# A change to a kernel

A Trainium2 kernel in raw Bass. Each change is traced through the code before it is run; then its result is given, and at the end why.

## The inputs

From the reference program:

~~~python
D_MODEL = 1024
BATCH = 1
SEQ = 512
DEPTH = 2
DA_HEADS = 4
DA_QK_DIM = 64
DA_V_DIM = 2 * DA_QK_DIM
DA_QK_WIDTH = DA_HEADS * 2 * DA_QK_DIM
DA_WIDTH = DA_HEADS * DA_V_DIM
ROPE_THETA = 500000.0
ROT_DIM = DA_QK_DIM // 4
Q_BLOCK = 128
HG_HEADS = 4
HG_K_DIM = 128
HG_V_DIM = 128
HG_K_WIDTH = HG_HEADS * HG_K_DIM
HG_V_WIDTH = HG_HEADS * HG_V_DIM
HG_CHUNK = 64
FFN_HIDDEN = -(-8 * D_MODEL // (3 * 256)) * 256
NORM_EPS = 1e-6
IN_SIZES = (DA_QK_WIDTH, DA_QK_WIDTH, DA_WIDTH,
            HG_K_WIDTH, HG_K_WIDTH, HG_K_WIDTH, HG_V_WIDTH, HG_V_WIDTH,
            D_MODEL, D_MODEL)
IN_WIDTH = sum(IN_SIZES)
D_MIX = D_MODEL
HEAD_DIM = 64
D_SC = D_MIX // 4
D_ATT = D_MIX // 2
D_CC = D_MIX // 4
N_Q_HEADS = D_ATT // HEAD_DIM
N_KV_HEADS = 2
GQA_GROUP = N_Q_HEADS // N_KV_HEADS
SC_WIDTH = 3
CC_WIDTH = 31
WINDOW = 128
BLOCK = 128
ROPE_THETA_2 = 10000.0
D_FF = 2816
LN_EPS = 1e-5
ALPHA = (2.0 * DEPTH) ** 0.25
BETA = (8.0 * DEPTH) ** -0.25
def setup_inputs(seed=0):
    out = dict(first_inputs(seed))
    for name, value in second_inputs(seed + 1).items():
        if name != "x":
            out[name + "_2"] = value
    return out
def setup_inputs(seed=0):
    import zlib
    import numpy as np
    out = dict(_drawn_inputs(seed))
    spreads = {}
    factors = {'da_norm': 4.342,
     'hg_norm': 6.102,
     'ffn_norm': 2.739,
     'attn_sink_2': 8.0,
     'cc_conv_b_2': 8.0,
     'cc_ln_g_2': 8.0,
     'cc_ln_b_2': 8.0}
    for name, (base, spread) in spreads.items():
        noise = np.random.default_rng([zlib.crc32(name.encode()), seed]).standard_normal(out[name].shape)
        drawn = base * np.exp(spread * noise) if base else spread * noise
        out[name] = __import__('jax').numpy.asarray(drawn.astype(out[name].dtype))
    for name, factor in factors.items():
        out[name] = (out[name] * factor).astype(out[name].dtype)
    return out
~~~

## The kernel

This version passes the check below. Parts that the changes do not touch are left out, as marked.

~~~python
import itertools
import math
from contextlib import ExitStack
import numpy as np
import concourse.bass as bass
from concourse import mybir
F32 = mybir.dt.float32
F32R = mybir.dt.float32r
U8 = mybir.dt.uint8
I32 = mybir.dt.int32
ALU = mybir.AluOpType
ACT = mybir.ActivationFunctionType
# ... lines 13 to 16 left out
DEPTH = 2
KT = D_MODEL // P
FF = 2816
FT = FF // P
CHUNK = 8
DOWN_ROWS = FT - CHUNK
DOWN_ORDER = (4, 5, 6, 7, 0, 1, 2, 3)
# ... lines 24 to 35 left out
N_PROJ, N_AB, N_WO, N_GU, N_DOWN = 48, 8, 8, 2 * FT, FT
CH1 = N_PROJ + N_AB + N_WO + N_GU + N_DOWN
CENTRED = (0, 1, 2, 5, 3, 4, 6, 7)
# ... lines 39 to 59 left out
T2_SB, T2_SC, T2_SH, T2_Q, T2_K, T2_V, T2_CA, T2_CG = 0, 2, 4, 6, 10, 11, 12, 14
CC_TAPS = 31
IN_TILES = (12, 14, 13, 15, 6, 10, 11, 7, 8, 2, 4, 9, 3, 5, 0, 1)
N_FIRST = 7
# ... lines 64 to 72 left out
C_AN, C_FN, C_DN, C_HN, C_LBF, C_LBB, C_LAM, C_LI, C_OLI = 0, 8, 16, 20, 24, 28, 32, 36, 37
C_FIN = 38
# ... lines 75 to 84 left out
def row(t, i):
    if isinstance(i, int):
        return t[:, i, :]
    return t[:, bass.ds(i, 1), :].rearrange("p a b -> p (a b)")
# ... lines 89 to 98 left out
def build(nc, a_parked, a_x, a_wts, a_par1, a_par2, a_pos, a_c1, a_m1, a_c2, a_out):
    ctx = ExitStack()
    with ctx:
# ... lines 102 to 111 left out
        h_hi = place("h_hi", [P, KT, SEQ], F32R)
        h_lo = place("h_lo", [P, KT, SEQ], F32R)
        raw = place("raw", [P, 2, CHUNK * P])
        w_hi = place("w_hi", [P, 2, CHUNK, P], F32R)
        w_lo = place("w_lo", [P, 2, CHUNK, P], F32R)
        m_base = offset[0]
        M = place("M", [P, 48, SEQ])
# ... lines 119 to 131 left out
        small = place("small", [P, 72])
# ... lines 133 to 154 left out
        stg = [tmp(f"stg{i}", 20 + i) for i in range(4)]
        mask_in = tmp("mask_in", 24, 2)
        squared = [tmp(f"squared{i}", 20 + i) for i in range(KT)]
        mu, mu_sq = tmp("mu", 28), tmp("mu_sq", 29)
# ... lines 159 to 181 left out
        PAD = CC_TAPS // 2
        up = tmp2("cc_padded", [P, 2, SEQ + 2 * PAD])
# ... lines 184 to 192 left out
        pe2 = [[tmp2(f"window_exps{j}{i}", [P, 3 * P + 1]) for i in range(2)] for j in range(2)]
        pT2 = [[tmp2(f"window_pT{j}{i}", [P, 3 * P]) for i in range(2)] for j in range(2)]
        cc = tmp2("cc_out", [P, 2, SEQ])
        high2 = (small[:, 0:2], small[:, 2:4])
# ... lines 197 to 203 stand in the diff
        ps += [ctx.enter_context(nc.psum_tensor(f"ps{i}", [P, SEQ], F32)) for i in range(5, 8)]
        rt = tmp("rt0", 26), tmp("rt1", 29)
        def view(t, off, *dims):
            ap = t[:]
# ... lines 208 to 218 left out
        def sem(name):
            return ctx.enter_context(nc.semaphore(name))
# ... lines 221 to 227 left out
        s_wlo = sem("w_lo_ready")
        s_used = sem("chunk_used")
        s_bank = sem("bank_taken")
# ... lines 231 to 233 left out
        s_xp = sem("x_before_ln_ready")
# ... lines 235 to 318 left out
        s_xc = sem("x_centered")
        s_xn = sem("x_normalized")
        s_fhi = sem("centred_hi_ready")
        s_flo = sem("centred_lo_ready")
# ... lines 323 to 328 stand in the diff
        q_vTp = sem("v2_transposed")
        q_vT = sem("v2_T_ready")
        q_qsw = sem("q_partner_ready")
        q_q = sem("q_rotated_ready")
# ... lines 333 to 354 left out
        def layer1(L):
# ... lines 356 to 358 left out
            gu = wo + N_WO // 2
# ... lines 360 to 395 left out
        def _(eng):
# ... lines 397 to 403 left out
            def split_hi(pair, s):
                eng.wait_ge(s_raw[s], (pair + 1) * 16)
                eng.wait_ge(s_used, pair * 2 + s + 1)
                act(w_hi[:, s].rearrange("p a b -> p (a b)"), raw[:, s, :], ACT.Copy).then_inc(s_whi, 1)
# ... lines 408 to 411 left out
            def split_chunk(c):
                split_hi(c // 2, c % 2)
            def h_hi_of(version, i, k, gain):
                eng.wait_ge(s_xr, 8 * version + i + 1)
                act(h_hi[:, k, :], x[:, k, :], ACT.Copy, scale=gain(k)).then_inc(s_hhi, 1)
# ... lines 417 to 435 left out
            def gate_up(pair0, f, scaled, folded=None):
                def turn(j, splits=(0, 1), folded=None):
                    for t in range(2):
                        pair = pair0 + j * 2 + t
                        n = f * FT + j * 2 + t
                        for s in splits if t == 0 else (0, 1):
                            split_hi(pair + 1, s)
                        if scaled:
                            eng.wait_ge(s_tg, n + 1)
                            act(stg[t][:], stg[t][:], ACT.Silu).then_inc(s_silu, 1)
                        elif folded is not None and t == 0:
                            eng.wait_ge(s_fg, folded + 1)
                            act(stg[0][:], stg[0][:], ACT.Silu, bias=folded_sums[:, 1:2]).then_inc(s_silu, 1)
                        else:
                            eng.wait_ge(s_used, pair * 2 + 3)
                            act(stg[t][:], ps[2 * t][:], ACT.Silu).then_inc(s_silu, 1)
# ... lines 452 to 458 stand in the diff
            eng.wait_ge(s_first, 48)
            eng.wait_ge(s_pre, 1)
            act(small[:, 16:32], small[:, 0:16], ACT.Exp).then_inc(s_sin, 1)
# ... lines 462 to 464 left out
            act(sin1[:], stg[2][:], ACT.Sin)
            act(cos1[:], stg[3][:], ACT.Sin).then_inc(s_sin, 1)
            eng.preload_act_table_set("natural_log_exp_and_others")
            eng.wait_ge(s_x, 16)
            for L in range(DEPTH):
# ... lines 470 to 477 left out
                act(small[:, 36:38], ps[6][:, 0:2], ACT.Exp).then_inc(s_lame, 1)
# ... lines 479 to 497 left out
                def rstd_from(bank, out, done):
                    act(out[:], bank[:], ACT.Ln, bias=epsc[:, 0:1], scale=1.0 / P)
                    eng.drain()
                    act(out[:], out[:], ACT.Exp, scale=-0.5).then_inc(done, 1)
# ... lines 502 to 621 left out
                def merge(j, end):
                    for s in range(2):
# ... lines 624 to 629 left out
                        act(row(mg_hi, j * 2 + s), stg[s][:], ACT.Copy).then_inc(s_hhi, 1)
                eng.wait_ge(s_bank, L * N_PROJ + N_PROJ + 2)
# ... lines 632 to 640 left out
                g0, c0 = (C_FIN, 0) if L == DEPTH - 1 else (C_AN, L + 1)
# ... lines 642 to 647 left out
            def layer_norm(i, L, c0, order):
                n = 3 * L + i
                to_matmul = n < 3 * DEPTH - 1
                def centred(q):
                    k = order[CENTRED[q]]
                    square(s_xc, n * KT + q + 1, q, k)
                    if to_matmul:
                        act(h_hi[:, k, :], x[:, k, :], ACT.Copy, scale=par(par2, L, C2_G[i] + k)).then_inc(s_fhi, 1)
                for j in range(KT - 1):
                    split_chunk(c0 + j + 2)
                    for q in {4: range(3), 5: range(3, 6), 6: (6,)}.get(j, ()):
                        centred(q)
                centred(7)
                split_chunk(c0 + 9)
                eng.wait_ge(s_mu, n + 1)
                act(mu[:], ps[5][:], ACT.Copy, scale=1.0 / D_MODEL).then_inc(s_mus, 1)
                eng.drain()
                act(mu_sq[:], mu[:], ACT.Square).then_inc(s_musq, 1)
                eng.wait_ge(s_var, n + 1)
                act(lnt[:], lnt[:], ACT.Ln, bias=epsc[:, 4:5])
                eng.drain()
                act(ps[4][:], lnt[:], ACT.Exp, scale=-0.5).then_inc(s_rstd, 1)
                for j in range(KT + 1):
                    if j < KT:
                        k = order[j]
                        eng.wait_ge(s_xn, n * KT + j + 1)
                        act(x[:, k, :], x[:, k, :], ACT.Identity, scale=par(par2, L, C2_G[i] + k),
# ... lines 675 to 689 stand in the diff
                if L == 0:
                    statistics(4, p_gu1)
                gate_up(p_gu1, 2 + 2 * L, L == 0, 1 if L else None)
                split_pairs(p_down1, DOWN_ROWS // 2)
# ... lines 694 to 703 stand in the diff
                    eng.wait_ge(q_nm, P0 + p + 1)
                    eng.wait_ge(q_sk, L * QB + p // QB + 1)
                    if p >= 2:
                        eng.wait_ge(q_tp, P0 + p - 1)
                    f0, f1 = frame(qb)
                    at = 3 * P - (f1 - f0)
                    for i in range(2):
                        act(pe2[j][i][:, at:], scored[j][i][:, at:], ACT.Exp, bias=bias2[j][:, i:i + 1],
# ... lines 712 to 724 left out
                    for i in range(2):
                        last = act(pT2[j][i][:, f0:f1], ps[(5, 2)[i]][:, f0:f1], ACT.Copy)
                    last.then_inc(q_pT, 1)
                def mixed_hi(k, src):
# ... lines 729 to 735 stand in the diff
                for p in range(PAIRS + 1):
                    for n in chunks_done_before(p):
                        split_chunk(in0 + n + 2)
                        take(n)
# ... lines 740 to 764 left out
                for i in range(2):
                    eng.wait_ge(q_ccn, L * 2 + i + 1)
                    act(cc[:, i, :], cc[:, i, :], ACT.Silu, scale=par(par2, L, C2_CG + i),
                        bias=par(par2, L, C2_CLB + i))
# ... lines 769 to 778 left out
        def _(eng):
# ... lines 780 to 830 left out
            def layer_norm(i, L, order):
                n = 3 * L + i
                for j in range(1, 4):
                    eng.wait_ge(s_xp, n * 5 + j + 1)
                    eng.drain()
                    last = eng.tensor_tensor(sq[0][:], x[:, order[0], :] if j == 1 else sq[0][:], x[:, order[j], :],
                                             ALU.add)
                last.then_inc(s_xs, 1)
                add_squares(5 + n, 1, 6)
                eng.wait_ge(s_xc, n * KT + 6)
                eng.tensor_tensor(sq[1][:], x[:, order[4], :], x[:, order[5], :], ALU.add)
                eng.wait_ge(s_xc, n * KT + 7)
                eng.drain()
                eng.tensor_tensor(sq[1][:], sq[1][:], x[:, order[6], :], ALU.add).then_inc(s_q, 1)
                add_squares(5 + n, 6, 7).then_inc(s_sqp, 1)
                eng.wait_ge(s_mus, n + 1)
                if n < 3 * DEPTH - 1:
                    eng.wait_ge(s_flo, n * KT + KT)
                for j in range(2, KT):
                    eng.tensor_tensor(x[:, order[j], :], x[:, order[j], :], mu[:], ALU.subtract).then_inc(s_xm, 1)
# ... lines 851 to 863 left out
        def _(eng):
            tt, ts, stt = eng.tensor_tensor, eng.tensor_scalar, eng.scalar_tensor_tensor
            for s in (s_wlo, s_used, s_bank, s_pair, s_ab):
                eng.sem_inc(s, 2)
            def split_lo(pair, s):
                eng.wait_ge(s_whi, pair * 2 + s + 1)
                tt(w_lo[:, s].rearrange("p a b -> p (a b)"), raw[:, s, :],
                   w_hi[:, s].rearrange("p a b -> p (a b)").bitcast(F32), ALU.subtract).then_inc(s_wlo, 1)
            def split_chunk(c):
                split_lo(c // 2, c % 2)
            def h_lo_of(hv, i, k, gain):
                eng.wait_ge(s_hhi, 8 * hv + i + 1)
                stt(h_lo[:, k, :], x[:, k, :], gain(k), h_hi[:, k, :].bitcast(F32),
                    ALU.mult, ALU.subtract).then_inc(s_hlo, 1)
            def next_stage(c0, order, bank, hv, gain):
                for i, k in enumerate(order):
                    eng.wait_ge(s_used, c0 + i + 3)
                    tt(x[:, k, :], x[:, k, :], bank(k)[:], ALU.add).then_inc(s_xr, 1)
                    split_chunk(c0 + i + 2)
                    h_lo_of(hv, i, k, gain)
            def down_rows(pair0):
                with eng.Fori(0, DOWN_ROWS // 2) as j:
                    for s in range(2):
# ... lines 887 to 897 stand in the diff
                        eng.wait_ge(s_rstd, n_rstd)
                        tt(stg[t][:], ps[2 * t][:], rstd[:], ALU.mult).then_inc(s_tg, 1)
                        tt(stg[2 + t][:], ps[2 * t + 1][:], rstd[:], ALU.mult).then_inc(s_pair, 1)
# ... lines 901 to 907 stand in the diff
                        eng.sem_inc(s_pair, 1)
                    eng.wait_ge(s_hidh, n + 1)
# ... lines 910 to 916 stand in the diff
                    turn(j, 1)
            def x_lo(hv, i, k):
                eng.wait_ge(s_hhi, 8 * hv + i + 1)
                tt(h_lo[:, k, :], x[:, k, :], h_hi[:, k, :].bitcast(F32), ALU.subtract).then_inc(s_hlo, 1)
            eng.wait_ge(s_first, 48)
            tt(small[:, 16:24], par1[:, 0, C_LBF:C_LBF + 8], par1[:, 1, C_LBF:C_LBF + 8], ALU.max)
            eng.drain()
            tt(small[:, 0:8], par1[:, 0, C_LBF:C_LBF + 8], small[:, 16:24], ALU.subtract)
            tt(small[:, 8:16], par1[:, 1, C_LBF:C_LBF + 8], small[:, 16:24], ALU.subtract)
# ... lines 926 to 969 left out
            for L in range(DEPTH):
# ... lines 971 to 1090 left out
                for h in range(HEADS):
# ... lines 1092 to 1212 left out
                    stt(stg[0][:], sc[:, 0, :], par(par1, L, C_DN + h), lnt[:], ALU.mult, ALU.mult).then_inc(s_ot, 1)
# ... lines 1214 to 1220 left out
                    tt(row(oa_lo, h), stg[0][:], row(oa_hi, h).bitcast(F32), ALU.subtract).then_inc(s_olo, 1)
# ... lines 1222 to 1228 left out
                with eng.Fori(0, N_AB // 2) as j:
                    for s in range(2):
                        n = j * 2 + s
                        eng.wait_ge(s_used, (p_ab + j) * 2 + s + 3)
                        eng.wait_ge(s_msig, L * KT + n + 1)
                        tt(stg[s][:], ps[2 * s][:], row(M, j + T_GATES[s]), ALU.mult)
                        tt(stg[2 + s][:], ps[2 * s + 1][:], row(M, j + T_GATES[2 + s]), ALU.mult).then_inc(s_ab, 1)
                        split_lo(p_ab + j + 1, s)
                        eng.drain()
                        tt(stg[s][:], stg[s][:], stg[2 + s][:], ALU.add).then_inc(s_m, 1)
                        eng.wait_ge(s_hhi, (3 * L + 1) * KT + n + 1)
                        tt(row(mg_lo, n), stg[s][:], row(mg_hi, n).bitcast(F32), ALU.subtract).then_inc(s_hlo, 1)
                next_stage(p_wo * 2, IN_ORDER, lambda k: ps[k % 2], 3 * L + 2, lambda k: par(par1, L, C_FN + k))
                gate_up(p_gu, L, 2 * L + 2)
# ... lines 1243 to 1251 stand in the diff
                def centred_lo(q):
                    if to_matmul:
                        k = order[CENTRED[q]]
                        eng.wait_ge(s_fhi, n * KT + q + 1)
                        stt(h_lo[:, k, :], x[:, k, :], par(par2, L, C2_G[i] + k), h_hi[:, k, :].bitcast(F32), ALU.mult,
                            ALU.subtract).then_inc(s_flo, 1)
                def take_mean(j):
                    k = order[j]
# ... lines 1260 to 1271 stand in the diff
                    if j >= 5:
                        eng.drain()
                    eng.wait_ge(s_used, c0 + j + 3)
                    evacuate(k).then_inc(s_xp if j < 5 else s_xc, 1)
                    if j == 4:
# ... lines 1277 to 1279 left out
                        centre(0).then_inc(s_xc, 1)
                        centre(1).then_inc(s_xc, 1)
                    elif j == 5:
                        centre(6)
                        centre(3).then_inc(s_xc, 1)
                        centre(4).then_inc(s_xc, 1)
                    if j < KT - 1:
                        split_chunk(c0 + j + 2)
                    if j == 4:
                        centre(2).then_inc(s_xc, 1)
# ... lines 1290 to 1306 left out
                stt(lnt[:], ps[7][:], 1.0 / D_MODEL, mu_sq[:], ALU.mult, ALU.subtract).then_inc(s_var, 1)
                split_chunk(c0 + 9)
                eng.drain()
                eng.wait_ge(s_rstd, 6 + n)
                for j in range(KT + 2):
                    if j < KT:
                        k = order[j]
                        if j >= 2:
                            eng.wait_ge(s_xm, n * 6 + j - 1)
# ... lines 1316 to 1334 stand in the diff
                    for _ in range(n):
                        i, t = divmod(next(taps), CC_TAPS)
                        if i == 2:
                            return
                        y = cc[:, i, :]
                        shifted = up[:, i, t:t + SEQ]
                        w = par(par2, L, i * CC_TAPS + C2_CW + t)
                        if t == 0:
                            ts(y, shifted, w, par(par2, L, C2_CB + i), ALU.mult, ALU.add)
                        else:
                            eng.drain()
                            last = stt(y, shifted, w, y, ALU.mult, ALU.add)
                            if t == CC_TAPS - 1:
                                last.then_inc(q_ccb, 1)
                def gated(i):
                    eng.wait_ge(s_bank, bank0 + 2 * i + 4)
# ... lines 1351 to 1356 left out
                def short_input(i):
                    eng.wait_ge(s_bank, bank0 + IN_TILES.index(T2_SH + i) + 3)
# ... lines 1359 to 1365 left out
                def short_output(i):
                    eng.drain()
                    eng.wait_ge(s_bank, bank0 + IN_TILES.index(T2_SB + i) + 3)
                    tt(ysc[:, i, :], ysc[:, i, :], row(M, T2_SB + i), ALU.mult).then_inc(q_y, 1)
                def mixed_lo(k, src):
                    eng.wait_ge(q_mhi, L * KT + MIX_ORDER.index(k) + 1)
                    tt(mixed[:, MIXED[k][1], :], src, mixed[:, MIXED[k][0], :].bitcast(F32),
                       ALU.subtract).then_inc(q_mlo, 1)
                def rotate_k(g):
# ... lines 1375 to 1378 left out
                    tt(kk2[:, g, :], kk2[:, g, :], ktmp[:, g, :], ALU.add).then_inc(q_q, 1)
                def rotate_q(t):
# ... lines 1381 to 1384 left out
                    tt(q2[t % 2][:], q2[t % 2][:], qtmp[:], ALU.add).then_inc(q_q, 1)
                def masked_max(p):
# ... lines 1387 to 1389 left out
                    for i in range(2):
                        eng.tensor_tensor_reduce(held(scored[j][i], p % QB), sc[:, i, f0:f1], band[:, f0:f1], DA_SCALE,
                                                 -3.0e38, ALU.add, ALU.max, high2[j][:, i:i + 1])
                    eng.drain()
                    stt(bias2[j], high2[j], -1.0, sinks2[:, 2 * t:2 * t + 2], ALU.mult, ALU.min).then_inc(q_nm, 1)
                def inverses(p):
                    eng.wait_ge(q_p, 2 * (P0 + p + 1))
                    eng.reciprocal(sums2[p % 2], sums2[p % 2]).then_inc(q_rc, 1)
                for a, b in ((0, PAD), (PAD + SEQ, SEQ + 2 * PAD)):
                    eng.memset(up[:, :, a:b], 0.0)
# ... lines 1400 to 1406 stand in the diff
                convolve(4)
                split_chunk(in0 + 5)
                gated(1)
                convolve(4)
                split_chunk(in0 + 6)
# ... lines 1412 to 1414 left out
                split_chunk(in0 + 7)
# ... lines 1416 to 1419 left out
                for p in range(PAIRS + 1):
# ... lines 1421 to 1437 left out
                    if p == 15:
# ... lines 1439 to 1442 left out
                        for i in range(2):
                            stt(cc[:, i, :], ps[6][:], -1.0 / 256, cc[:, i, :], ALU.mult, ALU.add).then_inc(q_ccx, 1)
# ... lines 1445 to 1454 left out
                for i in range(2):
                    mixed_lo(6 + i, cc[:, i, :])
                mixed_lo(5, ps[7][:])
# ... lines 1458 to 1468 stand in the diff
            def three(out, s, b, hi, lo, start, stop):
                mm(out, w_hi[:, s, b, :], hi, start=start, stop=False, skip_group_check=True)
                mm(out, w_hi[:, s, b, :], lo, start=False, stop=False, skip_group_check=True)
                return mm(out, w_lo[:, s, b, :], hi, start=False, stop=stop, skip_group_check=True)
            def chunk(out, s, k0=0, n=CHUNK, b0=0, hi=h_hi, lo=h_lo):
                for k in range(n):
                    last = three(out, s, b0 + k, hi[:, k0 + k, :], lo[:, k0 + k, :], k == 0, k == n - 1)
                return last
            def first_pair(pair0, banks, split0, order, bank_free, sums, sums_after=0):
                for s in range(2):
                    eng.wait_ge(s_wlo, pair0 * 2 + s + 3)
# ... lines 1480 to 1484 left out
                    last.then_inc(s_used, 1)
                    if s == sums_after:
                        sums()
            def paced(c, banks, split0, order, lag):
                for i in range(KT + lag):
                    for d, j in ((0, i), (1, i - lag)):
                        if not 0 <= j < KT:
                            continue
                        s = (c + d) % 2
                        if j == 0:
                            eng.wait_ge(s_wlo, c + d + 3)
                        if d == 0:
                            eng.wait_ge(s_hlo, split0 + j + 1)
                        k = order[j]
                        last = three(banks[d][:], s, k, h_hi[:, k, :], h_lo[:, k, :], j == 0, j == KT - 1)
                        if j == KT - 1:
                            last.then_inc(s_used, 1)
            def stats(n):
                eng.wait_ge(s_sqp, n + 1)
                mm(ps[7][:], ones[:], squared[0][:], start=True, stop=False)
                eng.wait_ge(s_sq, n * KT + KT)
                mm(ps[7][:], ones[:], squared[KT - 1][:], start=False, stop=True).then_inc(s_squ, 1)
            def gate_up(pair0, f, first, folded=False):
                def turn(j, t):
                    pair = pair0 + j * 2 + t
                    eng.wait_ge(s_pair, f * FT + j * 2 + t + 1)
                    for s in range(2):
                        eng.wait_ge(s_wlo, pair * 2 + s + 3)
# ... lines 1513 to 1522 stand in the diff
                    turn(j, 1)
            def down(pair0, f, before=None):
                eng.wait_ge(s_pair, FT * (f + 1) + 1)
                def turn(j, first):
                    for s in range(2):
                        eng.wait_ge(s_wlo, (pair0 + j) * 2 + s + 3)
                        hi, lo = row(hid_hi, j * 2 + s), row(hid_lo, j * 2 + s)
                        for n in DOWN_ORDER:
                            if first and s == 0 and n == 2:
                                eng.wait_ge(s_pair, FT * (f + 1) + 2)
                            last = three(ps[n][:], s, n, hi, lo, first and s == 0, False)
                        last.then_inc(s_used, 1)
# ... lines 1535 to 1539 left out
                for i, n in enumerate(DOWN_ORDER):
                    s = i % 2
                    eng.wait_ge(s_wlo, pair0 * 2 + DOWN_ROWS + i + 3)
# ... lines 1543 to 1547 left out
                    last.then_inc(s_used, 1)
# ... lines 1549 to 1553 left out
            for L in range(DEPTH):
# ... lines 1555 to 1560 left out
                mm(ps[6][:, 0:2], ones[:], small[:, 34:36], start=True, stop=True).then_inc(s_lamp, 1)
                for s in range(2):
                    eng.wait_ge(s_wlo, (p_proj + 1) * 2 + s + 3)
                    chunk(ps[2 + s][:], s).then_inc(s_used, 1)
                def swap(h):
                    hh = L * HEADS + h
                    eng.wait_ge(s_bank, projected(L, h, T_K))
# ... lines 1568 to 1583 left out
                for h in range(HEADS):
# ... lines 1585 to 1598 left out
                    def scores(qb):
                        if qb:
                            eng.wait_ge(s_p, hh * 8 + 2 * qb)
                        for i in range(2):
                            lo = 64 * i
# ... lines 1604 to 1611 left out
                    def products(bank, y, xx):
                        for c in range(QB):
                            cs = slice(c * P, (c + 1) * P)
                            last = mm(bank[:, cs], y[:, cs], xx[:, cs], start=(c == 0), stop=(c == QB - 1),
                                      skip_group_check=True)
# ... lines 1617 to 1717 left out
                for s in range(2):
                    eng.wait_ge(s_wlo, p_ab * 2 + s + 3)
                    eng.wait_ge(s_ab, L * N_AB + s + 1)
                    eng.wait_ge(s_bank, L * N_PROJ + N_PROJ + 1)
# ... lines 1722 to 1725 left out
                for s in range(2):
                    chunk(ps[2 * s + 1][:], s, n=4, b0=4, hi=ob_hi, lo=ob_lo).then_inc(s_used, 1)
                with eng.Fori(1, N_AB // 2) as j:
                    for s in range(2):
                        eng.wait_ge(s_wlo, (p_ab + j) * 2 + s + 3)
                        eng.wait_ge(s_ab, L * N_AB + j * 2 + s + 1)
                        chunk(ps[2 * s][:], s, n=4, b0=0, hi=oa_hi, lo=oa_lo)
                        chunk(ps[2 * s + 1][:], s, n=4, b0=4, hi=ob_hi, lo=ob_lo).then_inc(s_used, 1)
                merged0 = 8 * (3 * L + 1)
                for n in range(N_WO):
                    s = n % 2
                    eng.wait_ge(s_wlo, p_wo * 2 + n + 3)
# ... lines 1738 to 1745 left out
                    last.then_inc(s_used, 1)
# ... lines 1747 to 1751 left out
            def centre_sum(n):
                eng.wait_ge(s_xs, n + 1)
                mm(ps[4][:], ones[:], sq[0][:], start=True, stop=True).then_inc(s_cs, 1)
            def sums(n, last_tile):
                eng.wait_ge(s_q, n + 1)
                mm(ps[5][:], ones[:], sq[1][:], start=True, stop=False)
# ... lines 1758 to 1789 stand in the diff
                p_gu1, p_down1, p_in, p_out, p_gu2, p_down2 = layer2(L)
                h1 = 8 * (6 + 3 * L)
                def folded_gate_up(i, l, pair0, h, f, order):
# ... lines 1793 to 1806 stand in the diff
                    gate_up(p_gu1, 2 + 2 * L,
                            lambda: first_pair(p_gu1, ps[0:2], h1, DOWN_ORDER, down_bank, lambda: stats(4)))
                down(p_down1, 2 + 2 * L, lambda b: before_ln(0, b, p_in * 2))
# ... lines 1810 to 1816 stand in the diff
                        eng.wait_ge(s_bank, bank0 + n - 1)
                    chunk(ps[n if n < 4 else n % 2][:], n % 2).then_inc(s_used, 1)
                def partner_of_q(t):
                    eng.wait_ge(s_bank, bank0 + IN_TILES.index(T2_Q + t) + 3)
                    if t >= 2:
                        eng.wait_ge(q_mlo, L * KT + t - 1)
                    mm(ps[6 + t % 2][:], moves2[:, 0, :], row(M, T2_Q + t), start=True, stop=True).then_inc(q_qsw, 1)
                def copies_of_k():
                    eng.wait_ge(s_bank, bank0 + IN_TILES.index(T2_K) + 3)
# ... lines 1826 to 1832 stand in the diff
                n = N_FIRST - 1
                eng.wait_ge(s_wlo, in0 + n + 3)
                eng.wait_ge(s_bank, bank0 + n + 1)
                for k in range(KT):
                    if k == 2:
                        copies_of_k()
                    last = three(ps[n % 2][:], n % 2, k, h_hi[:, k, :], h_lo[:, k, :], k == 0, k == KT - 1)
                last.then_inc(s_used, 1)
                filled = itertools.count()
                def fill(steps):
                    for _ in range(steps):
# ... lines 1844 to 1846 left out
                        if k == 0:
                            eng.wait_ge(s_wlo, in0 + n + 3)
                            eng.wait_ge(s_bank, bank0 + n + 1)
                        last = three(ps[s][:], s, k, h_hi[:, k, :], h_lo[:, k, :], k == 0, k == KT - 1)
                        if k == KT - 1:
                            last.then_inc(s_used, 1)
                def scores2(p):
# ... lines 1854 to 1859 left out
                    for i in range(2):
                        lo = 64 * i
# ... lines 1862 to 1874 left out
                def product2(p):
# ... lines 1876 to 1878 left out
                    for f in range(f0, f1, P):
                        kb = qb - 1 + f // P
                        for i in range(2):
                            lo = 64 * i
                            last = mm(ps[6 + t % 2][lo:lo + 64, qb * P:(qb + 1) * P],
                                      vt2[:, kb * P + 64 * (t // 2):kb * P + 64 * (t // 2) + 64], pT2[p % 2][i][:, f:f + P],
                                      start=(qb == 0 and f == f0), stop=(qb == QB - 1 and f == f1 - P),
                                      skip_group_check=True)
# ... lines 1887 to 1919 left out
                for s in range(2):
                    eng.wait_ge(s_wlo, p_out * 2 + s + 3)
                    eng.wait_ge(s_bank, bank0 + N_IN2 + 1 + s)
# ... lines 1923 to 1937 left out
                for n in range(2, N_OUT2):
                    s = n % 2
                    eng.wait_ge(s_wlo, p_out * 2 + n + 3)
                    j = n - 2
                    if j < 5:
                        eng.wait_ge(s_xp, (3 * L + 1) * 5 + j + 1)
                    else:
                        eng.wait_ge(s_xc, (3 * L + 1) * KT + CENTRED.index(j) + 1)
                    out_steps(s, 0, 6)
# ... lines 1947 to 1953 stand in the diff
                if L == DEPTH - 1:
                    sums(3 * L + 2, DOWN_ORDER[-1])
def constants():
# ... lines 1957 to 1997 left out
def feed_forward(w_gu, w_down):
    gu = by_output(w_gu).reshape(2, FT, P, CHUNK, P).transpose(1, 0, 2, 3, 4)
    rows = w_down.reshape(FT, P, KT, P)
    last = rows[DOWN_ROWS:].transpose(2, 1, 0, 3)[list(DOWN_ORDER)]
    return [gu.reshape(N_GU, P, CHUNK, P), rows[:DOWN_ROWS], last]
# ... lines 2003 to 2059 left out
    parked = nc.dram_tensor("parked", (P, KT, SEQ), F32).ap()
# ... lines 2061 to 2063 left out
~~~

## The check

Each version is built for the chip and then run in the instruction-level simulator with its race detector on. The run must end, and the outputs must be finite and agree with the reference within bounds. A version can fail by a data race, a semaphore race, a deadlock, NaN or inf, wrong values, a read of memory that it has not written, or a refusal by the build. The simulator fills memory that was never written with NaN and refuses most reads of bytes that still belong to an earlier tile.

## Change 1, to the kernel above

~~~diff
--- before.py
+++ after.py
@@ -197,7 +197,7 @@
         bias2 = (small[:, 4:6], small[:, 6:8])
         sums2 = (small[:, 8:10], small[:, 10:12])
         sinks2 = small[:, 16:24]
-        folded_sums = small[:, 24:26]
+        folded_sums = small[:, 24:28]
         ps = [ctx.enter_context(nc.psum_tensor(f"ps{i}", [P, SEQ], F32)) for i in range(3)]
         sc = ctx.enter_context(nc.psum_tensor("sc", [P, 2, SEQ], F32))
         ps += [sc[:, 0, :], sc[:, 1, :]]
@@ -323,6 +323,7 @@
         s_fold = sem("centred_tile_used")
         s_fst = sem("gain_and_bias_sums_ready")
         s_fg = sem("centred_gate_scaled")
+        s_fu = sem("centred_up_scaled")
         q_sk = sem("sink_columns_written")
         q_y = sem("sc_output_ready")
         q_ksw = sem("k_copies_ready")
@@ -452,7 +453,7 @@
                         eng.wait_ge(s_hidf, n + 1)
                         act(row(hid_hi, j * 2 + t), stg[t][:], ACT.Copy).then_inc(s_hidh, 1)
                 eng.preload_act_table_set("silu_and_others")
-                turn(0, splits=() if scaled else (0, 1) if folded is None else (1,), folded=folded)
+                turn(0, splits=() if scaled or folded is not None else (0, 1), folded=folded)
                 with eng.Fori(1, FT // 2) as j:
                     turn(j)
                 eng.preload_act_table_set("natural_log_exp_and_others")
@@ -675,15 +676,16 @@
                             bias=par(par2, L, C2_B[i] + k)).then_inc(s_xr, 1)
                     if j and to_matmul:
                         k = order[j - 1]
-                        q = CENTRED.index(j - 1)
-                        if q < KT - 1:
-                            eng.wait_ge(s_fold, n * (KT - 1) + q + 1)
+                        if j < KT:
+                            eng.wait_ge(s_fold, n * (KT - 1) + j)
                         else:
-                            eng.wait_ge(s_used, c0 + KT + 3)
+                            eng.wait_ge(s_used, c0 + KT + 4)
                         eng.wait_ge(s_xr, 8 * (V2 + n) + j)
                         act(h_hi[:, k, :], x[:, k, :], ACT.Copy).then_inc(s_hhi, 1)
                     if j == 2 and to_matmul:
                         split_chunk(c0 + KT + 2)
+                    elif j == 6 and to_matmul:
+                        split_chunk(c0 + KT + 3)
             eng.wait_ge(s_const, 96)
             for L in range(DEPTH):
                 p_gu1, p_down1, p_in, p_out, p_gu2, p_down2 = layer2(L)
@@ -694,10 +696,12 @@
                 layer_norm(0, L, p_down1 * 2 + DOWN_ROWS, DOWN_ORDER)
                 in0, bank0, P0 = p_in * 2, BANK2 + L * N_IN2, L * PAIRS
                 def take(n):
+                    if n == 1:
+                        eng.wait_ge(s_fu, 4 * L + 1)
+                        act(row(M, T2_CG), row(M, T2_CG), ACT.Sigmoid, bias=folded_sums[:, 3:4]).then_inc(s_bank, 1)
+                        return
                     func = ACT.Sigmoid if n in SIGMOID_CHUNKS else ACT.Copy
                     eng.wait_ge(s_used, in0 + n + 3)
-                    if n == 1:
-                        eng.wait_ge(s_bank, bank0 + 3)
                     act(row(M, IN_TILES[n]), ps[n if n < 4 else n % 2][:], func).then_inc(s_bank, 1)
                 def exps(p):
                     j, qb = p % 2, p % QB
@@ -729,7 +733,8 @@
                     act(mixed[:, MIXED[k][0], :], src, ACT.Copy).then_inc(q_mhi, 1)
                 eng.preload_act_table_set("sigmoid_and_others")
                 for n in range(1, N_FIRST):
-                    split_chunk(in0 + n + 2)
+                    if n > 1:
+                        split_chunk(in0 + n + 2)
                     take(n)
                     if n == SIGMOID_CHUNKS[-1]:
                         eng.preload_act_table_set("natural_log_exp_and_others")
@@ -887,11 +892,12 @@
                         split_lo(pair0 + j + 1, s)
             def gate_up(pair0, f, n_rstd=None, folded=False):
                 scaled = n_rstd is not None
-                def turn(j, t, splits=(0, 1)):
+                def turn(j, t, folded=False):
                     pair = pair0 + j * 2 + t
                     n = f * FT + j * 2 + t
-                    for s in splits:
-                        split_lo(pair + 1, s)
+                    if not folded:
+                        split_lo(pair + 1, 0)
+                        split_lo(pair + 1, 1)
                     eng.wait_ge(s_used, pair * 2 + 4)
                     up = ps[2 * t + 1][:]
                     if scaled:
@@ -901,7 +907,11 @@
                         up = stg[2 + t][:]
                         eng.drain()
                     eng.wait_ge(s_silu, n + 1)
-                    done = tt(stg[t][:], stg[t][:], up, ALU.mult)
+                    if folded:
+                        eng.drain()
+                        done = stt(stg[0][:], stg[2][:], folded_sums[:, 3:4], stg[0][:], ALU.add, ALU.mult)
+                    else:
+                        done = tt(stg[t][:], stg[t][:], up, ALU.mult)
                     done.then_inc(s_hidf, 1)
                     if not scaled:
                         eng.drain()
@@ -910,7 +920,7 @@
                     tt(row(hid_lo, j * 2 + t), stg[t][:], row(hid_hi, j * 2 + t).bitcast(F32),
                        ALU.subtract).then_inc(s_hidl, 1)
                 if folded:
-                    turn(0, 0, splits=(1,))
+                    turn(0, 0, folded=True)
                     turn(0, 1)
                 with eng.Fori(1 if folded else 0, FT // 2) as j:
                     turn(j, 0)
@@ -1243,9 +1253,9 @@
                 down_rows(p_down)
                 g0, c0 = (C_FIN, 0) if L == DEPTH - 1 else (C_AN, L + 1)
                 next_stage(p_down * 2 + DOWN_ROWS, DOWN_ORDER, lambda k: ps[k], 3 * L + 3, lambda k: par(par1, c0, g0 + k))
-            def layer_norm(i, L, c0, order, evacuate, hv, folded_to=None, folded_done=None):
+            def layer_norm(i, L, c0, order, evacuate, hv, folded_to=()):
                 n = 3 * L + i
-                to_matmul = folded_to is not None
+                to_matmul = bool(folded_to)
                 def centre(j):
                     k = order[j]
                     return stt(x[:, k, :], ps[4][:], -1.0 / (4 * P), x[:, k, :], ALU.mult, ALU.add)
@@ -1260,12 +1270,13 @@
                     stt(x[:, k, :], ps[5][:], -1.0 / D_MODEL, x[:, k, :], ALU.mult, ALU.add)
                 def take_folded():
                     eng.wait_ge(s_fst, n + 1)
-                    eng.tensor_copy(folded_sums, ps[6][:, 0:2])
-                    eng.wait_ge(s_used, c0 + KT + 3)
-                    eng.drain()
-                    stt(folded_to, mu[:], folded_sums[:, 0:1], ps[0][:], ALU.mult, ALU.subtract)
-                    eng.drain()
-                    stt(folded_to, folded_to, -1.0, ps[4][:], ALU.mult, ALU.mult).then_inc(folded_done, 1)
+                    eng.tensor_copy(folded_sums, ps[6][:, 0:4])
+                    eng.wait_ge(s_used, c0 + KT + 4)
+                    eng.drain()
+                    for s, (to, done) in enumerate(folded_to):
+                        stt(to, mu[:], folded_sums[:, 2 * s:2 * s + 1], ps[s][:], ALU.mult, ALU.subtract)
+                        eng.drain()
+                        stt(to, to, -1.0, ps[4][:], ALU.mult, ALU.mult).then_inc(done, 1)
                 for j, k in enumerate(order):
                     if j == 0 and n == 0:
                         eng.wait_ge(s_xa, KT)
@@ -1316,19 +1327,23 @@
                         tt(x[:, k, :], x[:, k, :], ps[4][:], ALU.mult).then_inc(s_xn, 1)
                     if j == 4 and to_matmul:
                         split_chunk(c0 + KT + 2)
+                    elif j == 8 and to_matmul:
+                        split_chunk(c0 + KT + 3)
                     if j >= 2 and to_matmul:
                         x_lo(hv, j - 2, order[j - 2])
                 if to_matmul:
                     take_folded()
-            def feed_forward(i, L, gu, dn, hv, f, n_rstd, folded_to, folded_done):
+            def feed_forward(i, L, gu, dn, hv, f, n_rstd, folded_to):
                 gate_up(gu, f, n_rstd, n_rstd is None)
                 down_rows(dn)
                 layer_norm(i, L, dn * 2 + DOWN_ROWS, DOWN_ORDER,
                            lambda k: stt(x[:, k, :], ps[k][:], 0.5 / ALPHA, x[:, k, :], ALU.mult, ALU.add), hv,
-                           folded_to, folded_done)
+                           folded_to)
+            to_gate_up = (stg[0][:], s_fg), (stg[2][:], s_fu)
+            to_mixer = (row(M, T2_CA), s_bank), (row(M, T2_CG), s_fu)
             for L in range(DEPTH):
                 p_gu1, p_down1, p_in, p_out, p_gu2, p_down2 = layer2(L)
-                feed_forward(0, L, p_gu1, p_down1, 7 + 3 * L, 2 + 2 * L, None if L else 5, row(M, T2_CA), s_bank)
+                feed_forward(0, L, p_gu1, p_down1, 7 + 3 * L, 2 + 2 * L, None if L else 5, to_mixer)
                 in0, bank0, P0 = p_in * 2, BANK2 + L * N_IN2, L * PAIRS
                 taps = itertools.count()
                 def convolve(n):
@@ -1400,7 +1415,6 @@
                 for a in (0, SEQ + 1):
                     eng.memset(usc[:, :, a:a + 1], 0.0)
                 ts(sinks2, par2[:, L, C2_SINK:C2_SINK + 8], -1.0, None, ALU.mult)
-                split_chunk(in0 + 3)
                 gated(0)
                 convolve(4)
                 split_chunk(in0 + 4)
@@ -1458,11 +1472,11 @@
                 assert next(taps) >= 2 * CC_TAPS
                 layer_norm(1, L, p_out * 2, IN_ORDER,
                            lambda k: stt(x[:, k, :], ps[k % 2][:], 1.0 / ALPHA, x[:, k, :], ALU.mult, ALU.add), 8 + 3 * L,
-                           stg[0][:], s_fg)
+                           to_gate_up)
                 if L < DEPTH - 1:
-                    feed_forward(2, L, p_gu2, p_down2, 9 + 3 * L, 3 + 2 * L, None, stg[0][:], s_fg)
+                    feed_forward(2, L, p_gu2, p_down2, 9 + 3 * L, 3 + 2 * L, None, to_gate_up)
                 else:
-                    feed_forward(2, L, p_gu2, p_down2, 9 + 3 * L, 3 + 2 * L, None, None, None)
+                    feed_forward(2, L, p_gu2, p_down2, 9 + 3 * L, 3 + 2 * L, None, ())
         @block.tensor
         def _(eng):
             mm = eng.matmul
@@ -1513,10 +1527,7 @@
                         chunk(ps[2 * t + s][:], s).then_inc(s_used, 1)
                 eng.wait_ge(s_pair, f * FT + 1)
                 first()
-                if folded:
-                    eng.wait_ge(s_wlo, pair0 * 2 + 6)
-                    chunk(ps[3][:], 1).then_inc(s_used, 1)
-                else:
+                if not folded:
                     turn(0, 1)
                 with eng.Fori(1, FT // 2) as j:
                     turn(j, 0)
@@ -1758,32 +1769,39 @@
                 eng.wait_ge(s_xc, n * KT + KT)
                 mm(ps[5][:], ones[:], x[:, last_tile, :], start=False, stop=True).then_inc(s_mu, 1)
                 stats(5 + n)
-            def gain_sums(i, L, c, lo, hi):
+            def gain_sums(i, L, c, s, lo, hi):
                 if lo == 0:
-                    eng.wait_ge(s_wlo, c + 3)
+                    eng.wait_ge(s_wlo, c + s + 3)
+                out = ps[6][:, 2 * s:2 * s + 2]
                 for k in range(lo, hi):
                     gain_and_bias = par2[:, L, C2_G[i] + k:C2_G[i] + k + 9:8]
-                    mm(ps[6][:, 0:2], w_hi[:, 0, k, :].bitcast(F32), gain_and_bias, start=(k == 0), stop=False)
-                    last = mm(ps[6][:, 0:2], w_lo[:, 0, k, :].bitcast(F32), gain_and_bias, start=False, stop=(k == KT - 1))
-                if hi == KT:
+                    mm(out, w_hi[:, s, k, :].bitcast(F32), gain_and_bias, start=(s == 0 and k == 0), stop=False,
+                       skip_group_check=True)
+                    last = mm(out, w_lo[:, s, k, :].bitcast(F32), gain_and_bias, start=False,
+                              stop=(s == 1 and k == KT - 1), skip_group_check=True)
+                if s == 1 and hi == KT:
                     last.then_inc(s_fst, 1)
-            def folded_chunk(i, L, c, order, bank_free):
+            def folded_pair(i, L, c, order, bank_free):
                 n = 3 * L + i
-                def step(q):
-                    k = order[CENTRED[q]]
-                    eng.wait_ge(s_flo, n * KT + q + 1)
-                    last = three(ps[0][:], 0, k, h_hi[:, k, :], h_lo[:, k, :], q == 0, q == KT - 1)
-                    last.then_inc(s_fold if q < KT - 1 else s_used, 1)
+                def step(s, q, j):
+                    k = order[j]
+                    if s == 0:
+                        eng.wait_ge(s_flo, n * KT + q + 1)
+                    last = three(ps[s][:], s, k, h_hi[:, k, :], h_lo[:, k, :], q == 0, q == KT - 1)
+                    if q == KT - 1:
+                        last.then_inc(s_used, 1)
+                    elif s == 1:
+                        last.then_inc(s_fold, 1)
                 bank_free()
-                step(0)
-                step(1)
-                sums(n, order[-1])
-                for q in range(2, KT):
-                    if q >= 4:
-                        gain_sums(i, L, c, q, q + 1)
-                    step(q)
+                for q in range(KT):
+                    step(0, q, CENTRED[q])
+                    if q == 1:
+                        sums(n, order[-1])
+                for q in range(KT):
+                    gain_sums(i, L, c, 1, q, q + 1)
+                    step(1, q, q)
             def after_down(i, L, c):
-                folded_chunk(i, L, c, DOWN_ORDER, lambda: eng.wait_ge(s_xp, (3 * L + i) * 5 + 5))
+                folded_pair(i, L, c, DOWN_ORDER, lambda: eng.wait_ge(s_xp, (3 * L + i) * 5 + 5))
             def down_bank(s):
                 eng.wait_ge(s_xr, 8 * 2 * DEPTH + 5 + s)
             for L in range(DEPTH):
@@ -1793,14 +1811,14 @@
                     if order is DOWN_ORDER:
                         after_down(i, l, pair0 * 2)
                     else:
-                        folded_chunk(i, l, pair0 * 2, order, lambda: eng.wait_ge(s_xc, (3 * l + i) * KT + 7))
+                        folded_pair(i, l, pair0 * 2, order, lambda: eng.wait_ge(s_xc, (3 * l + i) * KT + 7))
                     eng.wait_ge(s_pair, f * FT + 2)
-                    paced(pair0 * 2 + 1, ps[1:3], h, order, 3)
+                    paced(pair0 * 2 + 2, ps[2:4], h, order, 3)
                 def before_ln(i, b, c):
                     if b == 4 * CHUNK + 6:
                         centre_sum(3 * L + i)
-                    if b == 7 * CHUNK + 6 and c is not None:
-                        gain_sums(i, L, c, 0, 4)
+                    if b >= 7 * CHUNK + 4 and c is not None:
+                        gain_sums(i, L, c, 0, 2 * (b - 7 * CHUNK - 4), 2 * (b - 7 * CHUNK - 3))
                 if L:
                     gate_up(p_gu1, 2 + 2 * L, lambda: folded_gate_up(2, L - 1, p_gu1, h1, 2 + 2 * L, DOWN_ORDER), True)
                 else:
@@ -1810,7 +1828,7 @@
                 in0, bank0, P0 = p_in * 2, BANK2 + L * N_IN2, L * PAIRS
                 eng.wait_ge(s_bank, bank0 + 2)
                 after_down(0, L, in0)
-                paced(in0 + 1, ps[1:3], h1 + 8, DOWN_ORDER, 3)
+                paced(in0 + 2, ps[2:4], h1 + 8, DOWN_ORDER, 3)
                 def in_chunk(n):
                     eng.wait_ge(s_wlo, in0 + n + 3)
                     if n >= 4:
@@ -1826,7 +1844,7 @@
                     for g in range(2):
                         mm(ps[(2, 3)[g]][:], moves2[:, 1 + g, :], M[:, T2_K, :], start=True, stop=True)
                         mm(ps[(5, 4)[g]][:], moves2[:, 3 + g, :], M[:, T2_K, :], start=True, stop=True).then_inc(q_ksw, 1)
-                for n in range(3, N_FIRST - 1):
+                for n in range(4, N_FIRST - 1):
                     in_chunk(n)
                 eng.wait_ge(s_const2, 64)
                 partner_of_q(0)
@@ -1947,7 +1965,7 @@
                     if n == 4:
                         centre_sum(3 * L + 1)
                     elif n == N_OUT2 - 1:
-                        gain_sums(1, L, p_gu2 * 2, 0, 4)
+                        gain_sums(1, L, p_gu2 * 2, 0, 0, KT)
                     out_steps(s, 6, 8)
                 gate_up(p_gu2, 3 + 2 * L, lambda: folded_gate_up(1, L, p_gu2, h1 + 16, 3 + 2 * L, IN_ORDER), True)
                 down(p_down2, 3 + 2 * L, lambda b: before_ln(2, b, None if L == DEPTH - 1 else layer2(L + 1)[0] * 2))
~~~

### Trace

1. Hunks in order.
- `folded_sums` grows from `small[:, 24:26]` to `24:28`.
- New semaphore `s_fu`.
- ScalarE `gate_up`: turn 0 makes no splits at t=0 when folded.
- ScalarE `layer_norm`: waits `s_fold` in order j, then `s_used` `c0+KT+4`; adds a split of chunk `c0+KT+3` at j=6.
- ScalarE `take(1)`: now an in-place Sigmoid on `row(M, T2_CG)` after `s_fu >= 4 * L + 1`. The split for n=1 is dropped.
- VectorE `gate_up`: folded turn with a `stt` on `stg[2]`.
- VectorE `layer_norm`/`take_folded`: loops over two (destination, semaphore) pairs, banks `ps[0]`, `ps[1]`. Split added at j=8, and `split_chunk(in0 + 3)` dropped.
- VectorE calls: `to_gate_up`, `to_mixer`.
- TensorE: `turn(0, 1)` dropped when folded; `gain_sums` per s in `ps[6]` columns 0:4; `folded_pair`; `paced` on chunks +2, +3 in `ps[2:4]`; `in_chunk` from 4.

2. Weight chunks. In `layer_norm` the splits reach `c0+9`, then `c0+10` (j=2 ScalarE, j=4 VectorE), then `c0+11` (j=6, j=8). `split_hi` for `c0+11` needs `s_used >= c0+12`; with the initial 2, that is chunks through `c0+9`, the second folded chunk. Does TensorE need anything from ScalarE beyond this point to finish that chunk? `step(1, q, q)` needs `s_flo` (all eight already waited by s=0) and `s_wlo` `c+1+3`, chunk `c0+9`, split before rstd. No cycle. After that, VectorE j=8 waits `s_whi`, and ScalarE at j=6 needs only `s_xn` 7, issued at VectorE j=6. Later owners: mixer loop starts at n=2 with chunk `in0+4`, VectorE likewise resumes at `in0 + 4`; gate_up t=1 splits pair0+2 on both engines. Each chunk is split once.

3. Overwriting `h_hi`. ScalarE overwrites tile `order[j-1]` after `s_fold >= n*7 + j`. The s=1 pass walks j in plain order (`step(1, q, q)`), incrementing `s_fold` for q=0..6, so the jth increment covers tile `order[j-1]`; the s=0 pass lies wholly earlier on TensorE, whose matmuls complete in program order. For j=8, `s_used >= c0+12` is the last step. `h_lo` follows `s_hhi` in `x_lo`. Ordered.

4. Banks of the folded pair. `ps[0]` is free by `bank_free`. `ps[1]` in the down case is evacuated as order position 5, later than `s_xp` 5. The s=1 pass follows `sums`, which waits `s_xc >= n*KT + KT`, so all evacuations are complete. `ps[6]` after down: `gain_sums` now begins at b=60; position 2 (`order[2]` = 6) was evacuated before `s_xs`, for which `centre_sum` at b=38 waits. Chunk `in0`'s `w_lo` needs `s_used` through `c0+6`, already complete when row 7 begins. `first_mm` is given only at s=0, k=0; columns 2:4 find cleared bits and overwrite first, as the Trainium skill's PSUM page allows for disjoint columns. VectorE reads `ps[6]` only after `s_fst`, raised at s=1, hi=KT.

5. Values. Column 2s is the gain sum, column 2s+1 the bias sum. The destination gets (ps[s] − mu·gain)·`ps[4]`, then bias column 1 or 3 is added in Silu, in the VectorE `stt`, or in Sigmoid. Both `stt`s have drains between dependent uses; at s=1 the destination is new, and `folded_sums` was drained. In each `stt`, whether two PSUM tensors are read: `mu` is SBUF with `ps[s]`; then `to` is SBUF with `ps[4]`. One PSUM tensor each, legal. Whether left-out layer-2 lines use columns 26:28 of `small` cannot be seen.

6. Folded gate_up. `stg[2]` is slot 22, also `squared[2]`; its last readers precede `s_sqp`, which `stats` needs before rstd. VectorE reads `stg[2]` itself after its own write and a drain. The ScalarE Silu waits `s_fg >= folded + 1`. `s_fg` increments: L=0 i=1 gives 1, L=0 i=2 gives 2, L=1 i=1 gives 3. The L=1 call passes `folded` 1 for its first gate_up, so it waits 2. Consistent.

7. The same count for `s_fu`, which is new, so no unchanged line can raise it. The initial `sem_inc(s, 2)` loop lists `s_wlo, s_used, s_bank, s_pair, s_ab`, not `s_fu`. Its only increments are `.then_inc(done, 1)` in `take_folded`, once per layer norm with a non-empty `folded_to`:
- L=0, i=0 (`to_mixer`): 1
- L=0, i=1 (`to_gate_up`): 2
- L=0, i=2 (`to_gate_up`, since L < DEPTH-1): 3
- L=1, i=0 (`to_mixer`): 4
- L=1, i=1 (`to_gate_up`): 5
- L=1, i=2: `()`, none.

The wait is `eng.wait_ge(s_fu, 4 * L + 1)`: L=0 asks for 1, satisfied by the first. L=1 asks for 5, but its intended producer, L=1 i=0, brings it only to 4.

8. Can the fifth arrive while ScalarE stands there? It comes from VectorE's `layer_norm(1, 1, ...)`, in `take_folded`. Before that, VectorE must pass `eng.wait_ge(s_fst, n + 1)` and `eng.wait_ge(s_rstd, 6 + n)` with n=4. `s_rstd` for n=4 is raised by ScalarE's `act(ps[4][:], lnt[:], ACT.Exp, ...)` in its own layer norm 1, later in the ScalarE stream than `take(1)`. VectorE's mixer also stops sooner: `split_chunk(in0 + 4)` waits `s_whi`, which ScalarE raises at n=2, after `take(1)`; and `gated(0)` waits `s_bank >= bank0+4`, the second of whose takes is this very Sigmoid. ScalarE waits on VectorE, VectorE on ScalarE. The cycle is closed on every schedule, with DEPTH = 2 reaching L=1.

9. Remaining places at L=0. `take(1)` increments `s_bank` after `s_fu`, and `s_fu` follows the CA increment on VectorE's in-order queue, so order of `s_bank` is kept. `in_chunk(4)` on `ps[0]` waits `bank0+3`, the CA tile's write, which has read `ps[0]`; n=5 on `ps[1]` waits `bank0+4`. `paced` on `ps[2:4]` follows layer-norm evacuation. Nothing earlier fails in printed lines.

10. Weighing. The certain fault is the `s_fu` threshold at L=1: 5 wanted, 4 available. The unseen use of `small[:, 26:28]` is only a possibility. The forecast is a run that gets through the first layer of the second model and then stops, with ScalarE waiting at `take(1)` for ever.

Verdict before the run: it deadlocks (chance of passing: 3 in 100).

### Result

The version deadlocked.

~~~text
DeadlockException: Deadlock detected!
simulate(): machine quiescent with 18 timeline(s) still parked — deadlock:
  core 0 I-17177: parked on SemWait { wait: SyncWait { sync_type: semaphore, id: 108, ant_name: Some("w_lo_ready"), wait_mode: sem_ge_imm, wait_value: Some(489), wait_reg: None }, receive_overhead_ns: 12 }
  core 0 I-18718: parked on SemWait { wait: SyncWait { sync_type: semaphore, id: 108, ant_name: Some("w_lo_ready"), wait_mode: sem_ge_reg, wait_value: None, wait_reg: Some("SP_tmp_158") }, receive_overhead_ns: 0 }
  core 0 I-3067: parked on SemWait { wait: SyncWait { sync_type: semaphore, id: 206, ant_name: Some("centred_up_scaled"), wait_mode: sem_ge_imm, wait_value: Some(5), wait_reg: None }, receive_overhead_ns: 8 }
  core 0 I-4290: parked on SemWait { wait: SyncWait { sync_type: semaphore, id: 216, ant_name: Some("window_exp_ready"), wait_mode: sem_ge_imm, wait_value: Some(40), wait_reg: None }, receive_overhead_ns: 35 }
[cut]
~~~

## Trying a fix

Steps 7 and 8 found this fault. The parked wait on `centred_up_scaled` for 5 is `take(1)` at L=1, where `s_fu` stands at 4. The `w_lo_ready` and `window_exp_ready` waits are likely downstream; the message is cut. The repair must count three increments per layer.

~~~diff
--- before.py
+++ after.py
@@ -698,5 +698,5 @@
                 def take(n):
                     if n == 1:
-                        eng.wait_ge(s_fu, 4 * L + 1)
+                        eng.wait_ge(s_fu, 3 * L + 1)
                         act(row(M, T2_CG), row(M, T2_CG), ACT.Sigmoid, bias=folded_sums[:, 3:4]).then_inc(s_bank, 1)
                         return
~~~

The wait becomes 1 at L=0 and 4 at L=1, exactly the counts after each mixer layer norm, all raised by VectorE in order. ScalarE then reads the finished `row(M, T2_CG)` and its bias sum. No space is added. The remaining risk is a fault later in L=1, or a hidden user of `small[:, 26:28]` that spoils values; the same code has already run through L=0, so passing is likely. Chance of passing: 90 in 100.

The patched version passed the check.

The run confirms that `s_fu` was the only fault this check finds, and the one-line patch, not run on a chip, cures it. Nothing of the change is given up and no order is added beyond what the in-place Sigmoid needs. "Three increments per layer" is not exact: L=1 gives only two, since its last norm has an empty `folded_to`; the threshold counts only the three of L=0. The printed code shows no other place to mend.

## Why change 1 failed

The deciding rule, from the code, is that a threshold must not exceed the increments its waiter can receive before it proceeds. The kernel before the change had no `s_fu`; the mixer's folded tile there was signalled through `s_bank` and the gate's through `s_fg`. On a chip (not run) the unreachable wait would hang too: the Trainium skill's page on debugging hangs names unsatisfiable semaphore waits as a cause.

The trace in hindsight. The forecast was right, with the right cause. Step 7 decided it by the running total, and step 8 closed the cycle through `gated(0)` and `s_rstd`.

Recounted, one item of step 1 is false: when folded, TensorE's `gate_up` did not call `turn(0, 1)` before the change either, and what the change drops there is the wait on `s_wlo` and `chunk(ps[3][:], 1)`. The forecast does not rest on it.

The open doubt in step 5, whether left-out layer-2 lines use columns 26:28 of `small`, is settled for this check: the patched version keeps `small[:, 24:28]` and passes. It also keeps the chunk splits, folded banks and `s_fold` order of steps 2 to 4. Step 4 leans on left-out lines, such as the down loop that calls `before_ln`. Step 5 names no place where the bias of the `T2_CA` tile is added, and the printed lines show none; the tail of `gated` is left out.

To carry over. When a change adds or alters a semaphore wait whose threshold is a formula in the layer index, list every increment per layer, including the layer that skips one, and at every layer compare the formula with the total that can arrive before the waiter proceeds.
